# A change to a kernel

A Trainium2 kernel in Tile for eight cores. Each change is traced through the code before it is run; then its result is given, and at the end why.

## The inputs

From the reference program:

~~~python
D_MODEL = 1024
BATCH = 1
SEQ = 1024
DEPTH = 1
N_META = 16
CHUNK = 64
GDN_HEADS = 8
GDN_DK = 128
GDN_DV = 128
GDN_CONV = 4
RET_HEADS = 4
RET_DK = 256
RET_DV = 256
D_FF = 2816
FFN_CONV = 3
ROPE_BASE = 10000.0
EPS = 1e-6
GDN_QK = GDN_HEADS * GDN_DK
GDN_V = GDN_HEADS * GDN_DV
RET_QK = RET_HEADS * RET_DK
RET_V = RET_HEADS * RET_DV
IN_WIDTHS = (GDN_QK, GDN_QK, GDN_V, GDN_V, GDN_HEADS, GDN_HEADS,
             RET_QK, RET_QK, RET_V, RET_V, D_MODEL, D_MODEL)
D_IN = sum(IN_WIDTHS)
SPLIT_IDX = tuple(int(i) for i in np.cumsum(IN_WIDTHS)[:-1])
kernel_name = 'hybrid_gdn_retention_convffn_meta'
_drawn_inputs = setup_float32
def setup_float32(seed: int = 0) -> dict:
    key = jax.random.key(0)
    ks = jax.random.split(key, 16)
    f32 = jnp.float32
    nrm = lambda k, shape, s: jax.random.normal(k, shape, f32) * s
    dt = jnp.exp(jax.random.uniform(ks[6], (DEPTH, GDN_HEADS), f32, math.log(1e-3), math.log(1e-1)))
    return {
        'x': nrm(ks[0], (BATCH, SEQ, D_MODEL), 1.0),
        'meta': nrm(ks[1], (N_META, D_MODEL), 1.0),
        'norm1': 1.0 + nrm(ks[2], (DEPTH, D_MODEL), 0.02),
        'w_in': nrm(ks[3], (DEPTH, D_MODEL, D_IN), D_MODEL ** -0.5),
        'gdn_conv_w': nrm(ks[4], (DEPTH, GDN_CONV, 2 * GDN_QK + GDN_V), GDN_CONV ** -0.5),
        'gdn_a_log': jnp.log(jax.random.uniform(ks[5], (DEPTH, GDN_HEADS), f32, 1.0, 16.0)),
        'gdn_dt_bias': dt + jnp.log(-jnp.expm1(-dt)),
        'gdn_norm': 1.0 + nrm(ks[7], (DEPTH, GDN_DV), 0.02),
        'w_out': nrm(ks[8], (DEPTH, D_MODEL, D_MODEL), D_MODEL ** -0.5),
        'norm2': 1.0 + nrm(ks[9], (DEPTH, D_MODEL), 0.02),
        'w_ffn_up': nrm(ks[10], (DEPTH, D_MODEL, 2 * D_FF), D_MODEL ** -0.5),
        'ffn_conv_w': nrm(ks[11], (DEPTH, FFN_CONV, 2 * D_FF), FFN_CONV ** -0.5),
        'ffn_conv_b': nrm(ks[12], (DEPTH, 2 * D_FF), 0.02),
        'w_ffn_down': nrm(ks[13], (DEPTH, D_FF, D_MODEL), D_FF ** -0.5),
        'norm_f': 1.0 + nrm(ks[14], (D_MODEL,), 0.02),
    }
def setup_float32(seed=0):
    import zlib
    import numpy as np
    out = dict(_drawn_inputs(seed))
    spreads = {}
    factors = {'norm1': 3.116, 'gdn_norm': 8.0, 'norm2': 10.973, 'ffn_conv_b': 22.117, 'norm_f': 23.601}
    for name, (base, spread) in spreads.items():
        noise = np.random.default_rng([zlib.crc32(name.encode()), seed]).standard_normal(out[name].shape)
        drawn = base * np.exp(spread * noise) if base else spread * noise
        out[name] = __import__('jax').numpy.asarray(drawn.astype(out[name].dtype))
    for name, factor in factors.items():
        out[name] = (out[name] * factor).astype(out[name].dtype)
    return out
def setup_inputs():
    return {k: jnp.asarray(v).astype(jnp.bfloat16) for k, v in setup_float32(0).items()}
~~~

## The kernel

This version passes the check below. Parts that the changes do not touch are left out, as marked.

~~~python
import ml_dtypes
import numpy as np
import concourse.bass as bass
from concourse import mybir
from concourse.kernels.custom_comms.mesh import (
    tile_mesh_allgather_device,
    tile_mesh_alltoall_device,
)
BF = mybir.dt.bfloat16
F32 = mybir.dt.float32
AF = mybir.ActivationFunctionType
AL = mybir.AluOpType
AX = mybir.AxisListType
NPBF = ml_dtypes.bfloat16
NM = 16
L = 1040
HALF = 528
D = 1024
KT = 8
FF = 2816
NFF = 22
# ... lines 22 to 25 left out
def chunk(n):
    return (0, NM) if n == 0 else (NM + 128 * (n - 1), 128)
def make_tables():
    p = np.arange(128)
    s, c = p[:, None], p[None, :]
    consts = [np.eye(128), (s <= c), (s > c), np.ones((128, 128)), (s < c), (s <= c)]
    consts += [(s % 2 == 0) & (c == s + 1), (s % 2 == 1) & (c == s - 1)]
    for b in (2, 4, 8, 16, 32, 64):
        consts.append((s // (2 * b) == c // (2 * b)) & ((s // b) % 2 == 1) & ((c // b) % 2 == 0))
    cb = np.stack([np.asarray(m, np.float32) for m in consts], 1).astype(NPBF)
    half = 128
    inv = 1.0 / (10000.0 ** (np.arange(half, dtype=np.float64) / half))
    ang = inv[:, None] * np.arange(L, dtype=np.float64)[None, :]
    rope = np.stack([np.cos(ang), np.sin(ang)], 1).astype(NPBF)
    pc = np.zeros((8, 128, 32), np.float64)
    mini = np.zeros((8, NM, NM), np.float32)
    for core in range(8):
        r, hf = core // 2, core % 2
        lg = np.log(1.0 - 2.0 ** (-5.0 - r))
        for n in range(5):
            c0, cn = chunk(n)
            t = 512 * hf + c0 + np.arange(cn) - 520.0
            pc[core, :cn, n] = np.exp(-lg * t) / 16.0
            pc[core, :cn, 5 + n] = np.exp(lg * t)
            pc[core, :cn, 10 + n] = np.exp(2 * lg * t) / 256.0
        pc[core, :, 15 + core] = 1.0
        pc[core, :, 23] = hf
        pc[core, :, 24] = 1.0 if core == 0 else 0.0
        pc[core, :, 25] = 1.0 - hf
# ... lines 55 to 57 left out
    return cb, rope, pc.astype(np.float32), mini.astype(NPBF)
def kernel(tc, ins, outs):
    nc = tc.nc
    V, S, G, T = nc.vector, nc.scalar, nc.gpsimd, nc.tensor
    out = outs[0][0]
    cb_np, rope_np, pc_np, mini_np = make_tables()
    cb_d = nc.inline_tensor(cb_np, name="cb_tab")
    rope_d = nc.inline_tensor(rope_np, name="rope_tab")
    pc_d = nc.inline_tensor(pc_np, name="pc_tab")
    mini_d = nc.inline_tensor(mini_np, name="mini_tab")
    pid = nc.partition_id()
    hf = pid % 2
    rh = pid // 2
    q4 = pid // 4
    x2 = ins["x"][0]
    wi = ins["w_in"][0].rearrange("(k p) c -> p k c", p=128)
# ... lines 74 to 80 stand in the diff
        V.memset(mh[:], -0.5)
# ... lines 82 to 93 stand in the diff
        lmask = cb[:, 8:14, :]
        pc = cst.tile([128, 32], F32, name="pc")
        nc.scalar.dma_start(out=pc[:], in_=pc_d[bass.ds(pid, 1), :, :].rearrange("a p c -> p (a c)"))
        mini = cst.tile([NM, NM], BF, name="mini")
        nc.scalar.dma_start(out=mini[:], in_=mini_d[bass.ds(pid, 1), :, :].rearrange("a p c -> p (a c)"))
        eps = cst.tile([128, 1], F32, name="eps")
        V.memset(eps[:], EPS)
        stA = cst.tile([28, 128], BF, name="stA")
        nc.scalar.dma_start(out=stA[0:8, :], in_=ins["norm1"][0].rearrange("(k p) -> k p", p=128))
# ... lines 103 to 109 stand in the diff
        n1, n2, cw = colA[:, 0:8], colA[:, 8:16], colA[:, 16:28]
        hd8 = cst.tile([128, 2, 8], BF, name="hd8")
        nc.scalar.dma_start(out=hd8[:, 0, :], in_=ins["gdn_a_log"][0].partition_broadcast(128))
        nc.scalar.dma_start(out=hd8[:, 1, :], in_=ins["gdn_dt_bias"][0].partition_broadcast(128))
        gnb = cst.tile([128, 128], BF, name="gnb")
        nc.scalar.dma_start(out=gnb[:], in_=ins["gdn_norm"][0].partition_broadcast(128))
# ... lines 116 to 136 stand in the diff
            m = mx.enter_context(tc.tile_pool(name="mx", bufs=1))
            wk = mx.enter_context(tc.tile_pool(name="wk", bufs=2))
# ... lines 139 to 147 stand in the diff
            wqkv = [wqk[:, :, 0:128], wqk[:, :, 128:256], wvt[:]]
            def load_x(i):
                t = xp.tile([128, D], BF, name="xt", tag="xt")
                if i == 0:
                    nc.sync.dma_start(out=t[0:NM, :], in_=ins["meta"][:, :])
                else:
                    nc.sync.dma_start(out=t[:], in_=x2[128 * (i - 1):128 * i, :])
                return t
            def norm_tile(i, t):
                c0, cn = chunk(i)
                sq = xp.tile([128, D], BF, name="sq", tag="sq", bufs=1)
                ms = xq.tile([128, 1], F32, name="ms", tag="ms")
                S.activation(sq[0:cn, :], t[0:cn, :], AF.Square, scale=1.0 / 32.0, accum_out=ms[0:cn, :])
                rs = xq.tile([128, 1], F32, name="rs", tag="rs")
# ... lines 162 to 232 stand in the diff
            V.tensor_reduce(zz[:], gab[:], AX.X, AL.add)
            hsel = m.tile([128, 2, 8], F32, name="hsel")
            V.tensor_tensor(hsel[:], hd8[:], oh.unsqueeze(1).to_broadcast([128, 2, 8]), AL.mult)
            hs = m.tile([128, 2], F32, name="hs")
            V.tensor_reduce(hs[:], hsel[:], AX.X, AL.add)
            z = m.tile([128, 2, 9], F32, name="z")
            V.tensor_scalar(z[:, 0, :], zz[:, :, 0], hs[:, 1:2], None, AL.add)
            V.tensor_scalar(z[:, 1, :], zz[:, :, 1], -1.0, None, AL.mult)
            az = m.tile([128, 2, 9], F32, name="az")
            V.tensor_scalar(az[:], z[:], -1.0, None, AL.mult)
            V.tensor_tensor(az[:], az[:], z[:], AL.max)
            ea = m.tile([128, 1], F32, name="ea")
            S.activation(ea[:], hs[:, 0:1], AF.Exp)
            S.activation(az[:], az[:], AF.Exp, scale=-1.0)
            S.activation(az[:], az[:], AF.Ln, bias=1.0)
            sp = m.tile([128, 2, 9], F32, name="sp")
            V.scalar_tensor_tensor(sp[:], z[:], 0.0, az[:], AL.max, AL.add)
            lgt = m.tile([128, 9], F32, name="lgt")
            V.tensor_scalar(lgt[:], sp[:, 0, :], ea[:], -1.0, AL.mult, AL.mult)
            V.memset(lgt[0:128, 0:1], 0.0)
            V.tensor_scalar(lgt[0:NM, 0:1], sp[0:NM, 0, 0:1], ea[0:NM, :], -1.0, AL.mult, AL.mult)
            lh = m.tile([128, 2, 9], BF, name="lh")
            V.tensor_copy(lh[:, 0, :], lgt[:])
# ... lines 256 to 262 stand in the diff
            ecol = m.tile([128, 3, 9], F32, name="ecol")
# ... lines 264 to 272 stand in the diff
                for j in range(2):
                    T.matmul(pss[0:cn, j, n:n + 1], lhsT=sqk[:, j, c0:c0 + cn], rhs=ones[:, 0:1], start=True, stop=True, skip_group_check=True)
            lqk = m.tile([128, 2, 9], F32, name="lqk")
            S.activation(lqk[:], pss[:], AF.Ln, bias=eps[:])
            fq = m.tile([128, 9], F32, name="fq")
            S.activation(fq[:], lqk[:, 0, :], AF.Exp, scale=-0.5)
            V.tensor_scalar(fq[:], fq[:], 128.0 ** -0.5, None, AL.mult)
            fq2 = m.tile([128, 9], F32, name="fq2")
            V.scalar_tensor_tensor(fq2[:], fq[:], 1.0 / 128.0, fq[:], AL.mult, AL.mult)
            nk = m.tile([128, 9], F32, name="nk")
            S.activation(nk[:], lqk[:, 1, :], AF.Exp, scale=0.5)
            sc = m.tile([128, 9], F32, name="sc")
            V.tensor_tensor(sc[:], lqk[:, 1, :], sp[:, 1, :], AL.add)
# ... lines 286 to 327 stand in the diff
                cn = chunk(n0)[1]
                C = slice(0, cn)
                gs = slice(n0, n0 + ng)
                c0 = chunk(n0)[0]
                ptk = pb([128, 4, 2, 128], "ptk")
                for i, n in enumerate(grp):
                    a0 = chunk(n)[0]
                    for j in range(2):
                        T.transpose(ptk[C, i, j, :], qkv[:, 1 + j, a0:a0 + cn], ident)
                for i, n in enumerate(grp):
                    S.mul(Rr[C, n, 0, :], ptk[C, i, 1, :], nk[C, n:n + 1])
                    V.tensor_scalar(Rr[C, n, 1, :], ptk[C, i, 0, :], neg[C, n:n + 1], None, AL.mult)
                    S.mul(PA[C, n, 2, :], ptk[C, i, 0, :], kds[C, n:n + 1])
                for i, n in enumerate(grp):
                    a0 = chunk(n)[0]
                    pk = pf([128, 2, 128], "pk")
                    T.matmul(pk[C, 0, C], lhsT=qkv[:, 1, a0:a0 + cn], rhs=qkv[:, 1, a0:a0 + cn], start=True, stop=False, skip_group_check=True)
                    T.matmul(pk[C, 1, C], lhsT=qkv[:, 1, a0:a0 + cn], rhs=qkv[:, 0, a0:a0 + cn], start=False, stop=True, skip_group_check=True)
                    V.scalar_tensor_tensor(PA[C, n, 0:2, C], pk[C, :, C], sc[C, n:n + 1], E2[C, i, :, C], AL.mult, AL.mult)
                ptu = pb([128, 4, 128], "ptu")
                for i, n in enumerate(grp):
                    T.transpose(ptu[C, i, C], PA[C, n, 0, C], ident[C, C])
                S.copy(UL[C, gs, C], ptu[C, 0:ng, C])
                for n in grp:
                    V.tensor_tensor(YX[C, n, 0, C], PA[C, n, 0, C], m1[C, 0, C], AL.mult)
                    V.tensor_tensor(YX[C, n, 1, C], UL[C, n, C], m1[C, 1, C], AL.mult)
                V.tensor_tensor(YX[C, gs, :, C], ident[C, C].unsqueeze(1).unsqueeze(1).to_broadcast([cn, ng, 2, cn]), YX[C, gs, :, C], AL.subtract)
            for lv in range(6):
                Lm = m.tile([128, 9, 128], BF, name="Lm", tag="Lm", bufs=3)
                for grp in GRPS:
                    n0, ng = grp[0], len(grp)
                    cn = chunk(n0)[1]
                    C = slice(0, cn)
                    gs = slice(n0, n0 + ng)
                    nl = 3 if cn == NM else 6
                    if lv >= nl:
                        continue
                    G.tensor_tensor(Lm[C, gs, C], UL[C, gs, C], lmask[C, lv, C].unsqueeze(1).to_broadcast([cn, ng, cn]), AL.mult)
                    pw = pf([128, 4, 128], "pw")
                    for i, n in enumerate(grp):
                        T.matmul(pw[C, i, C], lhsT=Lm[C, n, C], rhs=YX[C, n, 0, C], start=True, stop=True, skip_group_check=True)
# ... lines 369 to 384 stand in the diff
                C = slice(0, cn)
                gs = slice(n0, n0 + ng)
                c0 = chunk(n0)[0]
                for i, n in enumerate(grp):
                    pzz = pf([128, 2, 128], "pzz")
                    T.matmul(pzz[C, :, :], lhsT=YX[C, n, 0, C], rhs=Rr[C, n, :, :], start=True, stop=True)
                    S.copy(Zt[C, n, :, :], pzz[C, :, :])
                    if n > 0:
                        pa = pf([128, 2, 128], "pa")
                        T.matmul(pa[:], lhsT=Zt[:, n, 1, :], rhs=PA[:, n, 1:3, :], start=True, stop=True)
                        V.tensor_tensor(AQ[:, n, :, :], pa[:], AQa[:, n, :, :], AL.add)
            for n in range(8):
                cn = chunk(n)[1]
                C = slice(0, cn)
                pst = pf([128, 128], "pst")
                T.matmul(pst[:], lhsT=PA[C, n, 2, :], rhs=Zt[C, n, 0, :], start=True, stop=(n == 0))
                if n > 0:
                    T.matmul(pst[:], lhsT=AQ[:, n, 1, :], rhs=St[:, n, :], start=False, stop=True)
                V.tensor_copy(St[:, n + 1, :], pst[:])
            send = m.tile([128, 8, 3, 130], BF, name="send")
            for n in range(9):
                c0, cn = chunk(n)
                C = slice(0, cn)
                po = pf([128, 128], "po")
                T.matmul(po[C, :], lhsT=PA[C, n, 1, C], rhs=Zt[C, n, 0, :], start=True, stop=(n == 0))
                if n > 0:
                    T.matmul(po[C, :], lhsT=AQ[:, n, 0, :], rhs=St[:, n, :], start=False, stop=True)
                jk = wk.tile([128, 128], BF, name="jk", tag="jk")
                so = wk.tile([128, 4], F32, name="so", tag="so")
                S.activation(jk[C, :], po[C, :], AF.Square, accum_out=so[C, 0:1])
# ... lines 415 to 417 left out
                ya = wk.tile([128, 128], BF, name="ya", tag="ya")
                V.scalar_tensor_tensor(ya[C, :], po[C, :], so[C, 3:4], ga[C, n, :], AL.mult, AL.mult)
                pty = pb([128, 128], "pty")
                T.transpose(pty[:, C], ya[C, :], ident[C, C])
                if n > 0:
                    S.copy(send[:, n - 1, 0, 2:130], pty[:, 0:128])
                if n < 8:
                    V.tensor_copy(send[:, n, 0, 0:2], pty[:, cn - 2:cn])
            hh = rr.tile([128, KT, HALF], BF, name="hh")
            nc.sync.dma_start(out=hh[:], in_=hnT[:, :, bass.ds(hf * 512, HALF)])
            rope = rr.tile([128, 2, HALF], BF, name="rope")
            nc.scalar.dma_start(out=rope[:], in_=rope_d[:, :, bass.ds(hf * 512, HALF)])
            def load_r(o):
                w = w2p.tile([128, KT, 256], BF, name="wr", tag="wr")
                nc.sync.dma_start(out=w[:], in_=wi[:, :, bass.ds(rh * 256 + o, 256)])
                return w
            rqk = rr.tile([128, 2, 2, HALF], BF, name="rqk")
            for j, o in enumerate((4112, 5136)):
                w = load_r(o)
# ... lines 437 to 443 stand in the diff
                t1 = wk1.tile([128, 2, HALF], BF, name="t1", tag="t1")
                t2 = wk1.tile([128, 2, HALF], BF, name="t2", tag="t2")
                V.tensor_tensor(t1[:], raw[:], rope[:, 0, :].unsqueeze(1).to_broadcast([128, 2, HALF]), AL.mult)
                V.tensor_tensor(t2[:], raw[:], rope[:, 1, :].unsqueeze(1).to_broadcast([128, 2, HALF]), AL.mult)
                V.tensor_tensor(rqk[:, j, 0, :], t1[:, 0, :], t2[:, 1, :], AL.subtract)
                V.tensor_tensor(rqk[:, j, 1, :], t1[:, 1, :], t2[:, 0, :], AL.add)
            wv = load_r(6160)
            vp = rr.tile([128, 5, 256], BF, name="vp")
# ... lines 452 to 458 stand in the diff
            V.tensor_scalar(vf[:], vp[0:NM, 0, :], pc[0:NM, 25:26], None, AL.mult)
# ... lines 460 to 466 stand in the diff
            scT = rr.tile([128, 5, 128], BF, name="scT")
# ... lines 468 to 479 stand in the diff
                vv = vf[:] if n == 0 else vp[:, n, :]
                for b in range(2):
                    T.matmul(psr[:, b * 256:(b + 1) * 256], lhsT=kr[C, n, b * 128:(b + 1) * 128], rhs=vv, start=(n == 0 and b == 0), stop=(n == 4 and b == 1), skip_group_check=True)
                S.copy(Sr[:, n, :], psr[:])
            sall = m.tile([128, 8, 512], BF, name="sall", tag="T1")
            tile_mesh_allgather_device(tc, sall[:], Sr[:, 4, :], "R p f -> S p R f", replica_groups=GROUPS)
            spr = rr.tile([128, 512], BF, name="spr")
            V.tensor_scalar(spr[:], sall[:].rearrange("p (r h) f -> p r h f", h=2)[:, bass.ds(rh, 1), 0, :].rearrange("p a f -> p (a f)"), pc[:, 23:24], None, AL.mult)
            wgr = load_r(7184)
            wgb = load_r(9232)
            gr = rr.tile([128, 5, 512], BF, name="gr")
# ... lines 491 to 497 stand in the diff
                C = slice(0, cn)
                G.tensor_scalar(gr[C, n, 256:512], gr[C, n, 256:512], 0.5, 0.5, AL.mult, AL.add)
                G.tensor_tensor(gr[C, n, 0:256], gr[C, n, 0:256], gr[C, n, 256:512], AL.mult)
# ... lines 501 to 507 stand in the diff
                        T.matmul(po[C, :], lhsT=rqk[:, 0, b, c0:c0 + cn], rhs=Sr[:, n - 1, b * 256:(b + 1) * 256], start=False, stop=False)
                for b in range(2):
                    T.matmul(po[C, :], lhsT=rqk[:, 0, b, c0:c0 + cn], rhs=spr[:, b * 256:(b + 1) * 256], start=False, stop=(b == 1))
                jk = wk.tile([128, 256], BF, name="jkr", tag="jkr")
                so = wk.tile([128, 4], F32, name="sor", tag="so")
                osb = wk.tile([128, 256], F32, name="osb", tag="osb")
                S.mul(osb[C, :], po[C, :], pc[C, 5 + n:6 + n])
                S.activation(jk[C, :], osb[C, :], AF.Square, scale=1.0 / 16.0, accum_out=so[C, 0:1])
# ... lines 516 to 522 stand in the diff
                    if n > 0:
# ... lines 524 to 529 stand in the diff
                load_ff(pre, i)
            for tp in range(3):
# ... lines 532 to 545 stand in the diff
        V.tensor_tensor(yT[:].rearrange("p (r e) c -> p r e c", e=2), rv_[:, :, :, 0, :], recv[:].rearrange("p (r h) f -> p r h f", h=2)[:, :, bass.ds(q4, 1), 130:390].rearrange("p r a (e c) -> p r (a e) c", e=2), AL.add)
        h2 = fx.tile([128, KT, 130], BF, name="h2")
        h2n = fx.tile([128, KT, 130], BF, name="h2n")
# ... lines 549 to 562 stand in the diff
        S.activation(rst[:], pss2[:], AF.Sqrt, bias=eps[:], scale=1.0 / D)
        rsb = fx.tile([128, 130], F32, name="rsb")
# ... lines 565 to 572 stand in the diff
        for i in range(NFF):
            uv = []
            for h_ in range(2):
                blk = i + NFF * h_
                pu = pf([128, 130], "pu")
                for k in range(KT):
                    T.matmul(pu[:], lhsT=ffw[i][0][:, k, h_, :], rhs=hn2[:, k, :], start=(k == 0), stop=(k == KT - 1))
                t = fw.tile([128, 128], F32, name="ft", tag=f"ft{h_}")
                S.activation(t[:], pu[:, 2:130], AF.Identity, bias=fcol[:, 3, blk:blk + 1], scale=fcol[:, 2, blk:blk + 1])
                V.scalar_tensor_tensor(t[:], pu[:, 1:129], fcol[:, 1, blk:blk + 1], t[:], AL.mult, AL.add)
                o_ = fw.tile([128, 128], BF, name="fo", tag=f"fo{h_}")
                V.scalar_tensor_tensor(o_[:], pu[:, 0:128], fcol[:, 0, blk:blk + 1], t[:], AL.mult, AL.add)
                uv.append(o_)
            sa = fw.tile([128, 128], BF, name="sa", tag="sa")
            S.activation(sa[:], uv[0][:], AF.Silu)
            gg = fw.tile([128, 128], BF, name="gg", tag="gg")
            G.tensor_tensor(gg[:], sa[:], uv[1][:], AL.mult)
            for c in range(2):
                T.matmul(pdn[c][:], lhsT=gg[:], rhs=ffw[i][1][:, c * 512:(c + 1) * 512], start=False, stop=(i == NFF - 1), skip_group_check=True)
        fin = fx.tile([128, D], BF, name="fin")
        s3 = fx.tile([128, 4], F32, name="s3")
        jf = fx.tile([128, D], BF, name="jf")
        for c in range(2):
            S.activation(jf[:, c * 512:(c + 1) * 512], pdn[c][:], AF.Square, scale=1.0 / 32.0, accum_out=s3[:, c:c + 1])
        V.tensor_tensor(s3[:, 2:3], s3[:, 0:1], s3[:, 1:2], AL.add)
# ... lines 598 to 600 left out
        allo = fx.tile([128, 8, D], BF, name="allo")
        tile_mesh_allgather_device(tc, allo[:], fin[:], "R p f -> S p R f", replica_groups=GROUPS)
        nc.sync.dma_start(out=out.rearrange("(r p) f -> p r f", p=128), in_=allo[:])
~~~

## The check

Each version is built for the chip and then run in the instruction-level simulator with its race detector on. The run must end, and the outputs must be finite and agree with the reference within bounds. A version can fail by a data race, a semaphore race, a deadlock, NaN or inf, wrong values, a read of memory that it has not written, or a refusal by the build. The simulator fills memory that was never written with NaN and refuses most reads of bytes that still belong to an earlier tile. Tile gives a tile its slot at its first write; tiles of one tag take their slots in the order in which the code first writes them, while other ready work may be reordered; a deadlock over slots is found when the kernel is built.

## Change 1, to the kernel above

~~~diff
--- before.py
+++ after.py
@@ -74,7 +74,7 @@
     from contextlib import ExitStack
     es = ExitStack()
     with es:
-        ps = es.enter_context(tc.tile_pool(name="ps", bufs=8, space=bass.MemoryType.PSUM))
+        ps = es.enter_context(tc.tile_pool(name="ps", bufs=2, space=bass.MemoryType.PSUM))
         cst = es.enter_context(tc.tile_pool(name="cst", bufs=1))
         big = es.enter_context(tc.tile_pool(name="big", bufs=1))
         mh = cst.tile([128, 1], F32, name="mh")
@@ -82,12 +82,13 @@
         def rsqrt_eps(o, i_):
             G.tensor_scalar(o, i_, EPS, 1.0, AL.add, AL.mult)
             G.tensor_tensor(o, o, mh[0:o.shape[0], :], AL.pow)
-        def pf(shape, nm):
-            return ps.tile(shape, F32, name=nm, tag="ps")
-        def pb(shape, nm):
-            return ps.tile(shape, BF, name=nm, tag="ps")
+        NB = {"pp": 2, "pc": 4, "pr": 2}
+        def pf(shape, nm, tag="pc"):
+            return ps.tile(shape, F32, name=nm, tag=tag, bufs=NB[tag])
+        def pb(shape, nm, tag="pc"):
+            return ps.tile(shape, BF, name=nm, tag=tag, bufs=NB[tag])
         cb = cst.tile([128, 14, 128], BF, name="cb")
-        nc.scalar.dma_start(out=cb[:], in_=cb_d[:])
+        nc.scalar.dma_start(out=cb[:, 0:4, :], in_=cb_d[:, 0:4, :])
         ident, tri, strl, ones = (cb[:, i, :] for i in range(4))
         mask2 = cb[:, 4:6, :]
         m1 = cb[:, 6:8, :]
@@ -103,7 +104,7 @@
         nc.scalar.dma_start(out=stA[8:16, :], in_=ins["norm2"][0].rearrange("(k p) -> k p", p=128))
         for j in range(3):
             nc.scalar.dma_start(out=stA[16 + 4 * j:20 + 4 * j, :], in_=ins["gdn_conv_w"][0][:, bass.ds(pid * 128 + 1024 * j, 128)])
-        psA = pb([128, 28], "psA")
+        psA = pb([128, 28], "psA", "pr")
         T.transpose(psA[:], stA[:], ident[0:28, 0:28])
         colA = cst.tile([128, 28], F32, name="colA")
         V.tensor_copy(colA[:], psA[:])
@@ -116,21 +117,23 @@
         nfb = cst.tile([128, 1024], BF, name="nfb")
         stB = cst.tile([88, 2, 128], BF, name="stB")
         fcol = cst.tile([128, 4, 44], F32, name="fcol")
-        wo = big.tile([128, KT, D], BF, name="wo")
+        hnT = big.tile([128, KT, L], BF, name="hnT", tag="H")
         xT = big.tile([128, KT, 130], BF, name="xT")
         recv = big.tile([128, 8, 390], BF, name="recv")
         NPRE = 3
+        NPAIR = NFF // 2
         wup = ins["w_ffn_up"][0].rearrange("(k p) c -> p k c", p=128)
         wdn = ins["w_ffn_down"][0].rearrange("(k p) c -> p k c", p=128)
         ffw = {}
         def load_ff(pool, i):
-            wu = pool.tile([128, KT, 2, 128], BF, name=f"wu{i}")
-            wd = pool.tile([128, D], BF, name=f"wd{i}")
+            wu = pool.tile([128, KT, 2, 256], BF, name=f"wu{i}")
+            wd = pool.tile([128, 2, D], BF, name=f"wd{i}")
             for h_ in range(2):
-                c0 = h_ * FF + i * 128
-                nc.sync.dma_start(out=wu[:, :, h_, :], in_=wup[:, :, c0:c0 + 128])
-            nc.sync.dma_start(out=wd[:], in_=wdn[:, i, :])
-            ffw[i] = (wu, wd)
+                c0 = h_ * FF + i * 256
+                nc.sync.dma_start(out=wu[:, :, h_, :], in_=wup[:, :, c0:c0 + 256])
+            nc.sync.dma_start(out=wd[:], in_=wdn[:, 2 * i:2 * i + 2, :])
+            for e in range(2):
+                ffw[2 * i + e] = (wu[:, :, :, e * 128:(e + 1) * 128], wd[:, e, :])
         pre = es.enter_context(tc.tile_pool(name="pre", bufs=1))
         mx = ExitStack()
         with mx:
@@ -139,9 +142,8 @@
             wk1 = mx.enter_context(tc.tile_pool(name="wk1", bufs=1))
             w2p = mx.enter_context(tc.tile_pool(name="w2p", bufs=4))
             sx = ExitStack()
-            xp = sx.enter_context(tc.tile_pool(name="xp", bufs=3))
+            xp = sx.enter_context(tc.tile_pool(name="xp", bufs=9))
             xq = sx.enter_context(tc.tile_pool(name="xq", bufs=2))
-            hnT = m.tile([128, KT, L], BF, name="hnT")
             wqk = w2p.tile([128, KT, 256], BF, name="wqk", tag="wr")
             wvt = w2p.tile([128, KT, 128], BF, name="wvt", tag="wr")
             wgt = w2p.tile([128, KT, 272], BF, name="wgt", tag="wr")
@@ -162,71 +164,32 @@
                 rsqrt_eps(rs[0:cn, :], ms[0:cn, :])
                 xs = xq.tile([128, D], BF, name="xs", tag="xs")
                 V.tensor_scalar(xs[0:cn, :], t[0:cn, :], rs[0:cn, :], None, AL.mult)
-                pt = pb([128, KT, 128], "pt")
+                pt = pb([128, KT, 128], "pt", "pr")
                 for k in range(KT):
                     T.transpose(pt[:, k, 0:cn], xs[0:cn, k * 128:(k + 1) * 128], ident[0:cn, 0:cn])
                 V.tensor_tensor(hnT[:, :, c0:c0 + cn], pt[:, :, 0:cn], n1.unsqueeze(2).to_broadcast([128, KT, cn]), AL.mult)
-            xts = [load_x(0), load_x(1)]
             offs = [0, 1024, 2048, 3072, 8208]
-            for j, o in enumerate(offs[0:3]):
-                nc.sync.dma_start(out=wqkv[j], in_=wi[:, :, bass.ds(pid * 128 + o, 128)])
-            for i in range(9):
-                t = xts[i] if i < 2 else load_x(i)
-                norm_tile(i, t)
+            xts = [load_x(i) for i in range(4)]
             for j, o in enumerate(offs[3:5]):
                 nc.sync.dma_start(out=wgt[:, :, j * 128:(j + 1) * 128], in_=wi[:, :, bass.ds(pid * 128 + o, 128)])
             nc.sync.dma_start(out=wgt[:, :, 256:272], in_=wi[:, :, 4096:4112])
-            xr = xp.tile([128, D], BF, name="xr", bufs=1)
-            nc.sync.dma_start(out=xr[:], in_=x2[bass.ds(pid * 128, 128), :])
-            xh = xp.tile([2, 2, D], BF, name="xh", bufs=1)
-            nc.scalar.dma_start(out=xh[:, 0, :], in_=ins["meta"][14:16, :])
-            nc.scalar.dma_start(out=xh[:, 1, :], in_=x2.rearrange("(j t) d -> j t d", t=128)[bass.ds((pid + 7) % 8, 1), 126:128, :].rearrange("a t d -> (a t) d"))
-            xhs = xp.tile([2, D], BF, name="xhs", bufs=1)
-            V.tensor_tensor(xhs[:], xh[:, 0, :], xh[:, 1, :], AL.subtract)
-            V.scalar_tensor_tensor(xhs[:], xhs[:], pc[0:2, 24:25], xh[:, 1, :], AL.mult, AL.add)
-            ptx = pb([128, KT, 128], "ptx")
-            pth = pb([128, KT, 2], "pth")
-            for k in range(KT):
-                T.transpose(ptx[:, k, :], xr[:, k * 128:(k + 1) * 128], ident)
-                T.transpose(pth[:, k, :], xhs[:, k * 128:(k + 1) * 128], ident[0:2, 0:2])
-            V.tensor_copy(xT[:, :, 2:130], ptx[:])
-            V.tensor_copy(xT[:, :, 0:2], pth[:])
-            sx.close()
-            rr = mx.enter_context(tc.tile_pool(name="rr", bufs=1, reuse_waits="tile"))
-            diag = m.tile([128, 12, 128], BF, name="diag")
-            for j in range(12):
-                G.tensor_scalar(diag[:, j, :], ident, cw[:, j:j + 1], 0.0, AL.mult, AL.add)
-            u = m.tile([128, 3, 3 + L], BF, name="u", tag="T1")
-            V.memset(u[:, :, 0:3], 0.0)
-            qkv = m.tile([128, 3, L], BF, name="qkv")
-            GR = [(0, 400), (400, 384), (784, 256)]
-            for gi, (g0, gn) in enumerate(GR):
-                for j in range(3):
-                    pq = pf([128, 512], "pq")
-                    for k in range(KT):
-                        T.matmul(pq[:, 0:gn], lhsT=wqkv[j][:, k, :], rhs=hnT[:, k, g0:g0 + gn], start=(k == 0), stop=(k == KT - 1))
-                    (V.tensor_copy if j != 1 else S.copy)(u[:, j, 3 + g0:3 + g0 + gn], pq[:, 0:gn])
-                for j in range(3):
-                    pcv = pf([128, 512], "pcv")
-                    for a in range(4):
-                        T.matmul(pcv[:, 0:gn], lhsT=diag[:, 4 * j + a, :], rhs=u[:, j, g0 + a:g0 + a + gn], start=(a == 0), stop=(a == 3))
-                    S.activation(qkv[:, j, g0:g0 + gn], pcv[:, 0:gn], AF.Silu)
+            xts += [load_x(i) for i in range(4, 9)]
+            for j, o in enumerate(offs[0:3]):
+                nc.sync.dma_start(out=wqkv[j], in_=wi[:, :, bass.ds(pid * 128 + o, 128)])
+            nc.sync.dma_start(out=cb[:, 4:14, :], in_=cb_d[:, 4:14, :])
             gz = m.tile([128, 9, 256], BF, name="gz", tag="T5")
             V.memset(gz[:, 0, :], 0.0)
             gab = m.tile([128, 9, 2, 8], F32, name="gab")
             V.memset(gab[:, 0, :, :], 0.0)
             for n in range(9):
-                c0, cn = chunk(n)
-                pg = pf([128, 512], "pg")
+                norm_tile(n, xts[n])
+                c0, cn = chunk(n)
+                pg = pf([128, 512], "pg", "pp")
                 for k in range(KT):
                     T.matmul(pg[0:cn, 0:272], lhsT=hnT[:, k, c0:c0 + cn], rhs=wgt[:, k, :], start=(k == 0), stop=(k == KT - 1))
                 S.activation(gz[0:cn, n, 0:128], pg[0:cn, 0:128], AF.Silu)
                 S.activation(gz[0:cn, n, 128:256], pg[0:cn, 128:256], AF.Tanh, scale=0.5)
                 V.tensor_copy(gab[0:cn, n, :, :], pg[0:cn, 256:272].rearrange("p (a b) -> p a b", a=2))
-            ga = m.tile([128, 9, 128], BF, name="ga")
-            G.tensor_scalar(ga[:], gz[:, :, 128:256], 0.5, 0.5, AL.mult, AL.add)
-            G.tensor_tensor(ga[:], ga[:], gz[:, :, 0:128], AL.mult)
-            G.tensor_tensor(ga[:], ga[:], gnb[:].unsqueeze(1).to_broadcast([128, 9, 128]), AL.mult)
             oh = pc[:, 15:23]
             V.tensor_tensor(gab[:], gab[:], oh.unsqueeze(1).unsqueeze(1).to_broadcast([128, 9, 2, 8]), AL.mult)
             zz = m.tile([128, 9, 2], F32, name="zz")
@@ -256,7 +219,7 @@
             V.tensor_tensor(lh[:, 1, :], lgt[:], lh[:, 0, :], AL.subtract)
             lhf = m.tile([128, 2, 9], F32, name="lhf")
             V.tensor_copy(lhf[:], lh[:])
-            pcol = pf([128, 3, 9], "pcol")
+            pcol = pf([128, 3, 9], "pcol", "pr")
             for i, lt in enumerate((tri, strl, ones)):
                 for e in range(2):
                     T.matmul(pcol[:, i, :], lhsT=lt, rhs=lh[:, e, :], start=(i == 0 and e == 0), stop=(e == 1), skip_group_check=True)
@@ -264,9 +227,65 @@
             S.activation(ecol[:], pcol[:], AF.Exp)
             neg = m.tile([128, 9], F32, name="neg")
             V.tensor_scalar(neg[:], ecol[:, 0, :], -1.0, None, AL.mult)
-            sqk = m.tile([128, 2, L], BF, name="sqk", tag="T3")
+            LT = m.tile([128, 2, 9, 128], BF, name="LT", tag="T4")
+            for e in range(2):
+                for n in range(9):
+                    G.tensor_scalar(LT[:, e, n, :], tri, lhf[:, e, n:n + 1], 0.0, AL.mult, AL.add)
+            ga = m.tile([128, 9, 128], BF, name="ga")
+            G.tensor_scalar(ga[:], gz[:, :, 128:256], 0.5, 0.5, AL.mult, AL.add)
+            G.tensor_tensor(ga[:], ga[:], gz[:, :, 0:128], AL.mult)
+            G.tensor_tensor(ga[:], ga[:], gnb[:].unsqueeze(1).to_broadcast([128, 9, 128]), AL.mult)
+            PA = m.tile([128, 9, 3, 128], BF, name="PA")
+            Rr = m.tile([128, 9, 2, 128], BF, name="Rr")
+            UL = m.tile([128, 9, 128], BF, name="UL")
+            YX = m.tile([128, 9, 2, 128], BF, name="YX")
+            Zt = m.tile([128, 9, 2, 128], BF, name="Zt")
+            AQa = m.tile([128, 9, 2, 128], BF, name="AQa")
+            St = m.tile([128, 9, 128], BF, name="St")
+            GRPS = ([0], [1, 2, 3, 4], [5, 6, 7, 8])
+            E2s = []
+            er = m.tile([128, 9, 128], BF, name="er")
+            for grp in GRPS:
+                n0, ng = grp[0], len(grp)
+                cn = chunk(n0)[1]
+                C = slice(0, cn)
+                gs = slice(n0, n0 + ng)
+                c0 = chunk(n0)[0]
+                pd = pf([128, 4, 128], "pd")
+                for e in range(2):
+                    T.matmul(pd[C, 0:ng, C], lhsT=strl[:, C], rhs=LT[:, e, gs, C], start=(e == 0), stop=(e == 1))
+                E = wk.tile([128, 4, 128], BF, name="E", tag="E")
+                S.activation(E[C, 0:ng, C], pd[C, 0:ng, C], AF.Exp)
+                pe = pf([128, 4, 128], "pe")
+                for e in range(2):
+                    T.matmul(pe[:, 0:ng, C], lhsT=ones, rhs=LT[:, e, gs, C], start=(e == 0), stop=(e == 1))
+                S.activation(er[:, gs, C], pe[:, 0:ng, C], AF.Exp)
+                for n in grp:
+                    V.tensor_scalar(AQa[:, n, 1, :], ident, ecol[:, 2, n:n + 1], None, AL.mult)
+                E2 = wk1.tile([128, 4, 2, 128], BF, name="E2", tag="E2", bufs=3)
+                V.tensor_tensor(E2[C, 0:ng, :, C], E[C, 0:ng, C].unsqueeze(2).to_broadcast([cn, ng, 2, cn]), mask2[C, :, C].unsqueeze(1).to_broadcast([cn, ng, 2, cn]), AL.mult)
+                E2s.append(E2)
+            diag = m.tile([128, 12, 128], BF, name="diag")
+            for j in range(12):
+                G.tensor_scalar(diag[:, j, :], ident, cw[:, j:j + 1], 0.0, AL.mult, AL.add)
+            u = m.tile([128, 3, 3 + L], BF, name="u", tag="T1")
+            V.memset(u[:, :, 0:3], 0.0)
+            qkv = m.tile([128, 3, L], BF, name="qkv")
+            GR = [(0, 400), (400, 384), (784, 256)]
+            for gi, (g0, gn) in enumerate(GR):
+                for j in range(3):
+                    pq = pf([128, 512], "pq", "pp")
+                    for k in range(KT):
+                        T.matmul(pq[:, 0:gn], lhsT=wqkv[j][:, k, :], rhs=hnT[:, k, g0:g0 + gn], start=(k == 0), stop=(k == KT - 1))
+                    (V.tensor_copy if j != 1 else S.copy)(u[:, j, 3 + g0:3 + g0 + gn], pq[:, 0:gn])
+                for j in range(3):
+                    pcv = pf([128, 512], "pcv", "pp")
+                    for a in range(4):
+                        T.matmul(pcv[:, 0:gn], lhsT=diag[:, 4 * j + a, :], rhs=u[:, j, g0 + a:g0 + a + gn], start=(a == 0), stop=(a == 3))
+                    S.activation(qkv[:, j, g0:g0 + gn], pcv[:, 0:gn], AF.Silu)
+            sqk = wk1.tile([128, 2, L], BF, name="sqk", tag="raw")
             V.tensor_tensor(sqk[:], qkv[:, 0:2, :], qkv[:, 0:2, :], AL.mult)
-            pss = pf([128, 2, 9], "pss")
+            pss = pf([128, 2, 9], "pss", "pr")
             V.memset(pss[:], 1.0)
             for n in range(9):
                 c0, cn = chunk(n)
@@ -286,42 +305,28 @@
             S.activation(sc[:], sc[:], AF.Exp, scale=-1.0)
             kds = m.tile([128, 9], F32, name="kds")
             V.tensor_tensor(kds[:], sc[:], ecol[:, 1, :], AL.mult)
-            LT = m.tile([128, 2, 9, 128], BF, name="LT", tag="T4")
-            for e in range(2):
-                for n in range(9):
-                    G.tensor_scalar(LT[:, e, n, :], tri, lhf[:, e, n:n + 1], 0.0, AL.mult, AL.add)
-            PA = m.tile([128, 9, 3, 128], BF, name="PA")
-            Rr = m.tile([128, 9, 2, 128], BF, name="Rr", tag="T3")
-            UL = m.tile([128, 9, 128], BF, name="UL")
-            YX = m.tile([128, 9, 2, 128], BF, name="YX")
-            Zt = m.tile([128, 9, 2, 128], BF, name="Zt")
-            AQa = m.tile([128, 9, 2, 128], BF, name="AQa", tag="T5")
-            St = m.tile([128, 9, 128], BF, name="St")
-            kq = qkv
-            GRPS = ([0], [1, 2, 3, 4], [5, 6, 7, 8])
-            E2s = []
+            xr = xp.tile([128, D], BF, name="xr", bufs=1)
+            nc.sync.dma_start(out=xr[:], in_=x2[bass.ds(pid * 128, 128), :])
+            xh = xp.tile([2, 2, D], BF, name="xh", bufs=1)
+            nc.scalar.dma_start(out=xh[:, 0, :], in_=ins["meta"][14:16, :])
+            nc.scalar.dma_start(out=xh[:, 1, :], in_=x2.rearrange("(j t) d -> j t d", t=128)[bass.ds((pid + 7) % 8, 1), 126:128, :].rearrange("a t d -> (a t) d"))
+            xhs = xp.tile([2, D], BF, name="xhs", bufs=1)
+            V.tensor_tensor(xhs[:], xh[:, 0, :], xh[:, 1, :], AL.subtract)
+            V.scalar_tensor_tensor(xhs[:], xhs[:], pc[0:2, 24:25], xh[:, 1, :], AL.mult, AL.add)
+            ptx = pb([128, KT, 128], "ptx", "pr")
+            pth = pb([128, KT, 2], "pth", "pr")
+            for k in range(KT):
+                T.transpose(ptx[:, k, :], xr[:, k * 128:(k + 1) * 128], ident)
+                T.transpose(pth[:, k, :], xhs[:, k * 128:(k + 1) * 128], ident[0:2, 0:2])
+            V.tensor_copy(xT[:, :, 2:130], ptx[:])
+            V.tensor_copy(xT[:, :, 0:2], pth[:])
+            sx.close()
+            rr = mx.enter_context(tc.tile_pool(name="rr", bufs=1, reuse_waits="tile"))
             for grp in GRPS:
                 n0, ng = grp[0], len(grp)
-                cn = chunk(n0)[1]
-                C = slice(0, cn)
+                c0, cn = chunk(n0)
                 gs = slice(n0, n0 + ng)
-                c0 = chunk(n0)[0]
-                pd = pf([128, 4, 128], "pd")
-                for e in range(2):
-                    T.matmul(pd[C, 0:ng, C], lhsT=strl[:, C], rhs=LT[:, e, gs, C], start=(e == 0), stop=(e == 1))
-                E = wk.tile([128, 4, 128], BF, name="E", tag="E")
-                S.activation(E[C, 0:ng, C], pd[C, 0:ng, C], AF.Exp)
-                pe = pf([128, 4, 128], "pe")
-                for e in range(2):
-                    T.matmul(pe[:, 0:ng, C], lhsT=ones, rhs=LT[:, e, gs, C], start=(e == 0), stop=(e == 1))
-                er = wk.tile([128, 4, 128], BF, name="er", tag="er")
-                S.activation(er[:, 0:ng, C], pe[:, 0:ng, C], AF.Exp)
-                V.tensor_tensor(AQa[:, gs, 0, C], qkv[:, 0, c0:c0 + cn * ng].rearrange("p (n c) -> p n c", n=ng), er[:, 0:ng, C], AL.mult)
-                for n in grp:
-                    V.tensor_scalar(AQa[:, n, 1, :], ident, ecol[:, 2, n:n + 1], None, AL.mult)
-                E2 = wk1.tile([128, 4, 2, 128], BF, name="E2", tag="E2", bufs=3)
-                V.tensor_tensor(E2[C, 0:ng, :, C], E[C, 0:ng, C].unsqueeze(2).to_broadcast([cn, ng, 2, cn]), mask2[C, :, C].unsqueeze(1).to_broadcast([cn, ng, 2, cn]), AL.mult)
-                E2s.append(E2)
+                V.tensor_tensor(AQa[:, gs, 0, 0:cn], qkv[:, 0, c0:c0 + cn * ng].rearrange("p (n c) -> p n c", n=ng), er[:, gs, 0:cn], AL.mult)
             AQ = m.tile([128, 9, 2, 128], BF, name="AQ", tag="T4")
             for grp, E2 in zip(GRPS, E2s):
                 n0, ng = grp[0], len(grp)
@@ -369,16 +374,18 @@
                     W = wk.tile([128, 4, 128], BF, name="W", tag="W")
                     S.copy(W[C, 0:ng, C], pw[C, 0:ng, C])
                     nj = 1 if lv == nl - 1 else 2
-                    for h0 in range(0, ng, 2):
-                        hn = min(2, ng - h0)
-                        pz = pf([128, 2, 2, 128], "pz")
-                        for i in range(h0, h0 + hn):
-                            n = grp[i]
-                            T.matmul(pz[C, i - h0, 0, C], lhsT=YX[C, n, 1, C], rhs=W[C, i, C], start=True, stop=True, skip_group_check=True)
-                            if nj == 2:
-                                T.matmul(pz[C, i - h0, 1, C], lhsT=W[C, i, C], rhs=YX[C, n, 1, C], start=True, stop=True, skip_group_check=True)
-                        hs_ = slice(n0 + h0, n0 + h0 + hn)
-                        V.tensor_tensor(YX[C, hs_, 0:nj, C], YX[C, hs_, 0:nj, C], pz[C, 0:hn, 0:nj, C], AL.subtract)
+                    b = 2 << lv
+                    hc = cn // 2
+                    def cols(t, par):
+                        return t.rearrange("p (g two b) -> p g two b", two=2, b=b)[:, :, par, :]
+                    pz = pf([128, 4, 2, 64], "pz")
+                    for i, n in enumerate(grp):
+                        T.matmul(pz[C, i, 0, 0:hc], lhsT=YX[C, n, 1, C], rhs=cols(W[C, i, C], 0), start=True, stop=True, skip_group_check=True)
+                        if nj == 2:
+                            T.matmul(pz[C, i, 1, 0:hc], lhsT=W[C, i, C], rhs=cols(YX[C, n, 1, C], 1), start=True, stop=True, skip_group_check=True)
+                    for j in range(nj):
+                        yv = YX[C, gs, j, C].rearrange("p n (g two b) -> p n g two b", two=2, b=b)[:, :, :, j, :]
+                        V.tensor_tensor(yv, yv, pz[C, 0:ng, j, 0:hc].rearrange("p n (g b) -> p n g b", b=b), AL.subtract)
             for grp in GRPS:
                 n0, ng = grp[0], len(grp)
                 cn = chunk(n0)[1]
@@ -437,7 +444,7 @@
                 raw = wk1.tile([128, 2, HALF], BF, name="raw", tag="raw")
                 for b in range(2):
                     for g0 in (0, 264):
-                        pr = pf([128, 512], "pr")
+                        pr = pf([128, 512], "pr", "pp")
                         for k in range(KT):
                             T.matmul(pr[:, 0:264], lhsT=w[:, k, b * 128:(b + 1) * 128], rhs=hh[:, k, g0:g0 + 264], start=(k == 0), stop=(k == KT - 1))
                         S.copy(raw[:, b, g0:g0 + 264], pr[:, 0:264])
@@ -452,7 +459,7 @@
             vf = rr.tile([NM, 256], BF, name="vf")
             for n in range(5):
                 c0, cn = chunk(n)
-                pr = pf([128, 256], "prv")
+                pr = pf([128, 256], "prv", "pp")
                 for k in range(KT):
                     T.matmul(pr[0:cn, :], lhsT=hh[:, k, c0:c0 + cn], rhs=wv[:, k, :], start=(k == 0), stop=(k == KT - 1))
                 S.mul(vp[0:cn, n, :], pr[0:cn, :], pc[0:cn, n:n + 1])
@@ -460,7 +467,7 @@
             kr = rr.tile([128, 5, 256], BF, name="kr")
             for n in range(5):
                 c0, cn = chunk(n)
-                ptr = pb([128, 256], "ptr")
+                ptr = pb([128, 256], "ptr", "pr")
                 for b in range(2):
                     T.transpose(ptr[0:cn, b * 128:(b + 1) * 128], rqk[:, 1, b, c0:c0 + cn], ident)
                 S.copy(kr[0:cn, n, :], ptr[0:cn, :])
@@ -468,12 +475,12 @@
             for n in range(5):
                 c0, cn = chunk(n)
                 C = slice(0, cn)
-                psc = pf([128, 128], "psc")
+                psc = pf([128, 128], "psc", "pr")
                 for b in range(2):
                     T.matmul(psc[C, C], lhsT=rqk[:, 1, b, c0:c0 + cn], rhs=rqk[:, 0, b, c0:c0 + cn], start=(b == 0), stop=(b == 1))
                 V.tensor_tensor(scT[C, n, C], psc[C, C], mini[:] if n == 0 else tri, AL.mult)
             Sr = rr.tile([128, 5, 512], BF, name="Sr")
-            psr = pf([128, 512], "psr")
+            psr = pf([128, 512], "psr", "pr")
             for n in range(5):
                 cn = chunk(n)[1]
                 C = slice(0, cn)
@@ -491,7 +498,7 @@
             for n in range(5):
                 c0, cn = chunk(n)
                 for j, w in enumerate((wgr, wgb)):
-                    pr = pf([128, 256], "prg")
+                    pr = pf([128, 256], "prg", "pp")
                     for k in range(KT):
                         T.matmul(pr[0:cn, :], lhsT=hh[:, k, c0:c0 + cn], rhs=w[:, k, :], start=(k == 0), stop=(k == KT - 1))
                     S.activation(gr[0:cn, n, j * 256:(j + 1) * 256], pr[0:cn, :], AF.Silu if j == 0 else AF.Tanh, scale=1.0 if j == 0 else 0.5)
@@ -501,7 +508,7 @@
             for n in range(5):
                 c0, cn = chunk(n)
                 C = slice(0, cn)
-                po = pf([128, 256], "por")
+                po = pf([128, 256], "por", "pr")
                 T.matmul(po[C, :], lhsT=scT[C, n, C], rhs=vp[C, n, :], start=True, stop=False)
                 for b in range(2):
                     if n > 0:
@@ -516,7 +523,7 @@
                 rsqrt_eps(so[C, 2:3], so[C, 0:1])
                 yb = wk.tile([128, 256], BF, name="yb", tag="yb")
                 V.scalar_tensor_tensor(yb[C, :], osb[C, :], so[C, 2:3], gr[C, n, 0:256], AL.mult, AL.mult)
-                pty = pb([128, 2, 128], "ptyb")
+                pty = pb([128, 2, 128], "ptyb", "pr")
                 for b in range(2):
                     T.transpose(pty[:, b, C], yb[C, b * 128:(b + 1) * 128], ident[C, C])
                 for hh_ in range(2):
@@ -524,6 +531,7 @@
                         S.copy(send[:, 4 * hh_ + n - 1, 1:3, 2:130], pty[:, :, 0:128])
                     if n < 4:
                         V.tensor_copy(send[:, 4 * hh_ + n, 1:3, 0:2], pty[:, :, cn - 2:cn])
+            wo = big.tile([128, KT, D], BF, name="wo", tag="H")
             for k in range(KT):
                 nc.sync.dma_start(out=wo[:, k, :], in_=ins["w_out"][0].rearrange("(k p) c -> p k c", p=128)[:, k, :])
             for i in range(NPRE):
@@ -532,14 +540,14 @@
                 nc.scalar.dma_start(out=stB[44 * (tp % 2):44 * (tp % 2) + 44, tp // 2, :], in_=ins["ffn_conv_w"][0][tp].rearrange("(k p) -> k p", p=128))
             nc.scalar.dma_start(out=stB[44:88, 1, :], in_=ins["ffn_conv_b"][0].rearrange("(k p) -> k p", p=128))
             nc.scalar.dma_start(out=nfb[:], in_=ins["norm_f"][:].partition_broadcast(128))
-            pfc = pb([128, 2, 88], "pfc")
+            pfc = pb([128, 2, 88], "pfc", "pr")
             for i in range(2):
                 T.transpose(pfc[:, i, :], stB[:, i, :], ident[0:88, 0:88])
             V.tensor_copy(fcol[:].rearrange("p a b -> p (a b)"), pfc[:].rearrange("p a b -> p (a b)"))
             tile_mesh_alltoall_device(tc, recv[:], send[:].rearrange("p a b c -> p a (b c)"), "R p S f -> S p R f", replica_groups=GROUPS)
         fx = es.enter_context(tc.tile_pool(name="fx", bufs=1, reuse_waits="tile"))
         fw = es.enter_context(tc.tile_pool(name="fw", bufs=3, reuse_waits="tile"))
-        for i in range(NPRE, NFF):
+        for i in range(NPRE, NPAIR):
             load_ff(fx, i)
         yT = fx.tile([128, KT, 130], BF, name="yT")
         rv_ = recv[:].rearrange("p (r h) (e c) -> p r h e c", h=2, e=3)
@@ -549,14 +557,14 @@
         sq2 = fx.tile([128, KT, 130], BF, name="sq2")
         hn2 = fx.tile([128, KT, 130], BF, name="hn2")
         for b0, bn in ((0, 3), (3, 3), (6, 2)):
-            pw = pf([128, 3, 130], "pwo")
+            pw = pf([128, 3, 130], "pwo", "pp")
             for b in range(b0, b0 + bn):
                 for k in range(KT):
                     T.matmul(pw[:, b - b0, :], lhsT=wo[:, k, b * 128:(b + 1) * 128], rhs=yT[:, k, :], start=(k == 0), stop=(k == KT - 1))
             bs = slice(b0, b0 + bn)
             V.tensor_tensor(h2[:, bs, :], pw[:, 0:bn, :], xT[:, bs, :], AL.add)
             S.activation(sq2[:, bs, :], h2[:, bs, :], AF.Square)
-        pss2 = pf([128, 130], "pss2")
+        pss2 = pf([128, 130], "pss2", "pp")
         for k in range(KT):
             T.matmul(pss2[:], lhsT=ones, rhs=sq2[:, k, :], start=(k == 0), stop=(k == KT - 1))
         rst = fx.tile([128, 130], F32, name="rst")
@@ -565,8 +573,8 @@
         V.reciprocal(rsb[:], rst[:])
         V.tensor_tensor(h2n[:], h2[:], n2.unsqueeze(2).to_broadcast([128, KT, 130]), AL.mult)
         V.tensor_tensor(hn2[:], h2n[:], rsb[:].unsqueeze(1).to_broadcast([128, KT, 130]), AL.mult)
-        pd0 = pf([128, 512], "pd0")
-        pd1 = pf([128, 512], "pd1")
+        pd0 = pf([128, 512], "pd0", "pr")
+        pd1 = pf([128, 512], "pd1", "pr")
         pdn = (pd0, pd1)
         for k in range(KT):
             T.matmul(pdn[k // 4][:, (k % 4) * 128:(k % 4 + 1) * 128], lhsT=h2[:, k, 2:130], rhs=ident, start=(k % 4 == 0), stop=False, skip_group_check=True)
~~~

### Trace

**Step 1. Inventory, in diff order.**
- PSUM pool: one tag of 8 slots becomes `NB = {"pp": 2, "pc": 4, "pr": 2}`. `cb` is loaded in two DMAs (planes 0:4, then 4:14).
- `psA` goes to tag `pr`.
- `hnT` moves to `big` under tag `H`. `load_ff` loads pairs: `wu` [128,8,2,256], `wd` [128,2,1024].
- `xp` gets 9 buffers. `xt` loads are issued early and weights are reordered.
- Each chunk is normalised and then gated in one loop. The qkv convolution, diag and residual transposes move down.
- `pcol` goes to `pr`. `LT`, `ga`, the E/er/E2 work and the convolution are reordered. `sqk` takes tag `raw` in `wk1`, and `er` becomes whole-size.
- `Rr` and `AQa` lose their shared tags. The `xr`/`xh` work and `sx.close()` come later, and `AQa[..., 0, ...]` gets its own loop.
- Level loop: `pz` becomes [128,4,2,64], only half of the columns are multiplied, and the update is strided.
- The remaining PSUM tiles that the diff touches get tags `pp` or `pr`. `wo` takes tag `H` after `hnT`, and FFN loads run to `NPAIR`.

**Step 2. PSUM slots.** 2 + 4 + 2 = 8 banks, exactly the hardware count. The largest tiles are 2048 bytes: `pt` is 8·128·2, `pd` is 4·128·4, `ptk` is 4·2·128·2, `pz` is 4·2·64·4. Does any phase hold more than its tag? `ptx` and `pth` fill `pr` together and both are then copied out. `psr` holds one `pr` slot while nothing else of that tag is written until its last copy. `pd0` and `pd1` take both `pr` slots, while `pss2` and the last `pwo` use `pp`; `pu` uses `pc`. No slot cycle appears.

**Step 3. The `cb` split.** Planes 4:14 are written by `nc.sync.dma_start(out=cb[:, 4:14, :], ...)`. Their first reader is the E2 product with `mask2`, later in the code. `ident`, `tri`, `strl`, `ones` are planes 0 to 3, written by the first DMA. Both halves have a writer before their readers.

**Step 4. `xt` and weight slots.** Nine `xt` tiles with nine buffers need no reuse. Tag `wr` has four slots: `wgt`, `wqk`, `wvt`, then the first `load_r`. The next `load_r` waits for `wgt` readers, which are earlier matmuls. That wait can be met.

**Step 5. Tag `H`.** `hnT` is last read by the `hh` DMA. `wo` is first written after the retention output loop, so its wait has only earlier work behind it. 16640 bytes covers `wo` at 16384.

**Step 6. Moved reads.** `er[:, gs, C]` is written for each group before `AQa[:, gs, 0, 0:cn]` reads the same columns; group 0 uses columns 0:16. Three E2 buffers hold the three live E2 tiles. `sqk` in tag `raw` is finished long before the two `raw` tiles.

**Step 7. FFN pairs.** Pair i covers columns `h_*FF + 256*i` and down-projection blocks 2i, 2i+1. For i = 0 the entries are 0 and 1; for i = 5, 10 and 11; for i = 10, 20 and 21. All 22 entries of `ffw` exist, with `wu[:, :, :, e*128:...]` matching the old block.

**Step 8. SBUF bytes, per partition.** Printed tiles: `cst` 7672, `big` 24960, `pre` 3·12288 = 36864, `m` about 75912, `wk` 9248, `wk1` 14528, `w2p` 17408, together 186592. With `xp`+`xq` (32784) or `rr` (32960) the peak is about 219552. The same count for the old code gives 210592. The Trainium skill's SBUF page gives 224 KiB active (229376) and about 208 KiB after the descriptor scratch. The simple sum lies above the second figure by about 6.4 KiB and below the first. This assumes that every tag of every open pool is reserved at once. A build refusal remains a real risk; it is not established by a line of the kernel.

**Step 9. The level loop: which columns are non-zero?** Take lv = 0, so b = 2, cn = 128, hc = 64. The table has `((s // b) % 2 == 1) & ((c // b) % 2 == 0)`: rows in odd blocks, columns in even blocks. `PA[..., 0, :]` is masked by plane 4, s < c, so it is upper. `UL` is its transpose, lower, and `Lm` keeps rows in odd blocks and columns in even ones. For instance, `Lm[2,0]` survives.

`T.matmul(pw..., lhsT=Lm, rhs=YX[..., 0, C])` gives W[i,j] = Σ_p Lm[p,i]·Y0[p,j]. Here p is in an odd block and i in an even one. Y0 is block diagonal with blocks of 2 at this time (identity minus the `m1` part), so j lies in p's block, which is odd. W therefore has rows 0,1,4,5,… and columns 2,3,6,7,…; all its even-block columns are zero.

**Step 10. Does the half taken hold the data?** `rhs=cols(W[C, i, C], 0)` takes parity 0: columns 0,1,4,5,…. These are the zero columns, so `pz[..., 0, :]` is zero. The full product Y0·W has its non-zeros in columns 2,3,6,7.

The second product is Σ_s W[s,p]·Y1[s,j], with s in an even block. Y1 is block diagonal, so j is even. The code takes `cols(YX[C, n, 1, C], 1)`: odd columns of Y1, whose non-zero rows are odd, where W's rows are zero. That product is zero too.

The update uses `[:, :, :, j, :]`: even columns for j = 0, odd for j = 1. Could a matching swap rescue it? No; destination and source agree with each other, and both name the empty half.

**Step 11. Later levels.** Since lv = 0 subtracts zeros, `YX` stays block diagonal with 2×2 blocks. At lv = 3, b = 16: Y0 is still within an odd 16-block, so W's columns are odd 16-blocks and parity 0 is again empty. At lv = 5, b = 64, nj = 1: columns 0:64 of W are zero. Chunk 0 with levels b = 2, 4, 8 behaves alike. The inverse never grows past pairs of tokens.

**Step 12. Size of the effect.** `pzz` multiplies `Rr` by `YX[C, n, 0, C]`, so `Zt`, the states `St` and every `po` use an inverse without coupling across pairs. Keys come through Silu, which has a positive mean, so key products do not average out over 128 tokens. The GDN output is normalised, scaled by `gdn_norm` (about 8) and sent into `wo`. The error is finite and not small.

**Step 13. Legality of the strided operands.** `pz` uses unit-step outputs of 64 columns, a single bank, and each output is a lone group read after its matmul. `yv` is updated in place element by element on VectorE with one PSUM input. No hazard shows.

**Step 14. Weighing.** The parity fault is certain on every schedule and gives finite wrong results. The space sum would stop the build earlier if all of it is reserved against the lower figure, which ranks second in likelihood. The forecast is wrong values.

Verdict before the run: it gives wrong values (chance of passing: 3 in 100).

### Result

The version was refused by the build.

~~~text
ValueError: Not enough space for pool "xp" with 28 kb per partition, max_allocated=0 in MemoryType.SB. There was 25.09375 kb per partition left
Pool allocated at kernel.py:178
~~~

## Trying a fix

Step 8 names this space risk: `xp` asks 28 kb where 25.09375 kb is left, and `rr` would not fit there either. Disjoint lifetimes in `m` can share slots without shrinking `xp`: gz/Zt and qkv/send. Steps 9 and 10 give the hidden parity fault, also mended.

~~~diff
--- before.py
+++ after.py
@@ -240,5 +240,5 @@
             UL = m.tile([128, 9, 128], BF, name="UL")
             YX = m.tile([128, 9, 2, 128], BF, name="YX")
-            Zt = m.tile([128, 9, 2, 128], BF, name="Zt")
+            Zt = m.tile([128, 9, 2, 128], BF, name="Zt", tag="T5")
             AQa = m.tile([128, 9, 2, 128], BF, name="AQa")
             St = m.tile([128, 9, 128], BF, name="St")
@@ -271,5 +271,5 @@
             u = m.tile([128, 3, 3 + L], BF, name="u", tag="T1")
             V.memset(u[:, :, 0:3], 0.0)
-            qkv = m.tile([128, 3, L], BF, name="qkv")
+            qkv = m.tile([128, 3, L], BF, name="qkv", tag="T3")
             GR = [(0, 400), (400, 384), (784, 256)]
             for gi, (g0, gn) in enumerate(GR):
@@ -381,9 +381,9 @@
                     pz = pf([128, 4, 2, 64], "pz")
                     for i, n in enumerate(grp):
-                        T.matmul(pz[C, i, 0, 0:hc], lhsT=YX[C, n, 1, C], rhs=cols(W[C, i, C], 0), start=True, stop=True, skip_group_check=True)
+                        T.matmul(pz[C, i, 0, 0:hc], lhsT=YX[C, n, 1, C], rhs=cols(W[C, i, C], 1), start=True, stop=True, skip_group_check=True)
                         if nj == 2:
-                            T.matmul(pz[C, i, 1, 0:hc], lhsT=W[C, i, C], rhs=cols(YX[C, n, 1, C], 1), start=True, stop=True, skip_group_check=True)
+                            T.matmul(pz[C, i, 1, 0:hc], lhsT=W[C, i, C], rhs=cols(YX[C, n, 1, C], 0), start=True, stop=True, skip_group_check=True)
                     for j in range(nj):
-                        yv = YX[C, gs, j, C].rearrange("p n (g two b) -> p n g two b", two=2, b=b)[:, :, :, j, :]
+                        yv = YX[C, gs, j, C].rearrange("p n (g two b) -> p n g two b", two=2, b=b)[:, :, :, 1 - j, :]
                         V.tensor_tensor(yv, yv, pz[C, 0:ng, j, 0:hc].rearrange("p n (g b) -> p n g b", b=b), AL.subtract)
             for grp in GRPS:
@@ -409,5 +409,5 @@
                     T.matmul(pst[:], lhsT=AQ[:, n, 1, :], rhs=St[:, n, :], start=False, stop=True)
                 V.tensor_copy(St[:, n + 1, :], pst[:])
-            send = m.tile([128, 8, 3, 130], BF, name="send")
+            send = m.tile([128, 8, 3, 130], BF, name="send", tag="T3")
             for n in range(9):
                 c0, cn = chunk(n)
~~~

The shared tags free 4608 + 6240 = 10848 bytes. With the 25696 left that makes 36544, against 32960 for `rr` and about 32.1 KiB for `xp` with `xq`. `Zt` waits only for the `ga` readers of `gz`; `send` waits for the last `qkv` reads, all earlier in the code. The swapped parities cover exactly the columns that a level changes. Remaining risks are padding, a slot cycle and a race in the reordered parts; they look small. Chance of passing: 85 in 100.

The patched version passed the check.

The run confirms that the patched version builds and passes the check; it was not run on a chip. The patch cures the space fault and keeps the whole change. It adds waits: the first write of `send` now waits for the last reads of `qkv`, and that of `Zt` for the last reads of `gz`. By the printed sizes `er` and `St` could share a slot in place of `gz` and `Zt`; that was not run. The parity edits ran only together with the space edits, so no run tests them alone.

## Why change 1 failed

A pool's tags are reserved at full size on top of the pools still open, whether or not their tiles are live together. The message bears this out: its 28 kb is the sum of all the tags of `xp`, 18432 bytes for nine `xt` tiles, 2048 each for `sq`, `xr` and `xhs`, and 4096 for `xh`, or 28672 in all, while 25696 were left. Before the change `xp` took 16384 bytes, because `bufs=3` held three `xt` tiles. Each preloaded FFN entry took 6144 bytes, half of a pair, so `pre` was 18432 bytes smaller.

On a chip. The build refuses this version, so no program exists and nothing reaches a chip.

The trace in hindsight. Step 8 had the numbers and step 14 misranked them. Step 8 wrote "it is not established by a line of the kernel", setting the active 224 KiB beside the usable 208 KiB as if either might bind. The Trainium skill's SBUF page says the descriptor scratch leaves about 208 KiB. The trace's count for the old code, 210592, lies under that limit of about 208 KiB and the new one lies over it.

It also never asked which pool comes first: 186592 + 28672 = 215264 already passes about 212,800 at `xp`. Adding the 25696 bytes left to 186592 gives 212288, so the sum was about 500 bytes off, likely small-tile padding. Step 14 then placed wrong values ahead of a refusal that precedes any run.

The parity fault of steps 9 to 11 holds by recount: W has its data in the odd blocks of columns, and the second product in the even ones. The patched version takes the opposite parity in all three places and passes, which agrees with that reading. No run shows the values that the wrong parity alone would give.

To carry over. When a change raises `bufs` or tile sizes, sum SBUF at each pool opening against the usable 208 KiB, not the active 224 KiB; a sum clearly above it is a build refusal and ranks before any wrong value.
